# A change to a kernel

A Trainium2 kernel in Tile. Each change is traced through the code before it is run; then its result is given, and at the end why.

## The inputs

From the reference program:

~~~python
D_MODEL = 1024
BATCH = 1
SEQ = 1024
DEPTH = 1
CTX_LEN = 256
GRID_W = 64
ROPE_BASE = 10000.0
NORM_EPS = 1e-6
DA_HEADS = 4
DA_QK_DIM = 64
DA_V_DIM = 2 * DA_QK_DIM
DA_WIDTH = DA_HEADS * DA_V_DIM
Q_BLOCK = 128
GLA_HEADS = 4
GLA_K_DIM = 64
GLA_V_DIM = 128
GLA_WIDTH = GLA_HEADS * GLA_V_DIM
GLA_GATE_RANK = 16
GLA_GATE_TAU = 16.0
GLA_CHUNK = 64
MIX_WIDTH = DA_WIDTH + GLA_WIDTH
IN_PROJ_SIZES = (DA_HEADS * 2 * DA_QK_DIM, DA_HEADS * 2 * DA_QK_DIM, DA_WIDTH,
                 GLA_HEADS * GLA_K_DIM, GLA_HEADS * GLA_K_DIM, GLA_WIDTH, GLA_WIDTH,
                 GLA_GATE_RANK, GLA_GATE_RANK)
IN_PROJ_DIM = sum(IN_PROJ_SIZES)
N_GROUPS = 4
EXPERTS_PER_GROUP = 8
N_EXPERTS = N_GROUPS * EXPERTS_PER_GROUP
TOP_K = 2
EXPERT_HIDDEN = 512
DISPATCH_BLOCK = 128
kernel_name = "hymba_diffattn_gla_hiermoe_dit_block"
_drawn_inputs = setup_inputs
def setup_inputs(seed: int = 0) -> dict:
    key = jax.random.key(seed)
    ks = jax.random.split(key, 24)
    f32 = jnp.float32
    D = D_MODEL
    nrm = lambda k, shape, s: jax.random.normal(k, shape, f32) * s
    gain = lambda k, shape: 1.0 + 0.02 * jax.random.normal(k, shape, f32)
    return {
        "x": nrm(ks[0], (BATCH, SEQ, D), 1.0),
        "c": nrm(ks[1], (BATCH, D), 1.0),
        "ctx": nrm(ks[2], (BATCH, CTX_LEN, D), 1.0),
        "c_ctx": nrm(ks[3], (D,), 1.0),
        "w_ada": nrm(ks[4], (DEPTH, D, 6 * D), 0.5 * D ** -0.5),
        "b_ada": nrm(ks[5], (DEPTH, 6 * D), 0.02),
        "norm_mix_g": gain(ks[6], (DEPTH, D)),
        "norm_ffn_g": gain(ks[7], (DEPTH, D)),
        "w_in": nrm(ks[8], (DEPTH, D, IN_PROJ_DIM), D ** -0.5),
        "da_lambda": nrm(ks[9], (DEPTH, 4, DA_QK_DIM), 0.1),
        "da_subln_g": gain(ks[10], (DEPTH, DA_V_DIM)),
        "gla_gate_w2": nrm(ks[11], (DEPTH, 2, GLA_GATE_RANK, GLA_HEADS * GLA_K_DIM), GLA_GATE_RANK ** -0.5),
        "gla_gate_b": nrm(ks[12], (DEPTH, 2, GLA_HEADS * GLA_K_DIM), 0.1),
        "gla_norm_g": gain(ks[13], (DEPTH, GLA_V_DIM)),
        "w_out": nrm(ks[14], (DEPTH, MIX_WIDTH, D), MIX_WIDTH ** -0.5),
        "router_group_w": nrm(ks[15], (DEPTH, D, N_GROUPS), D ** -0.5),
        "router_group_b": nrm(ks[16], (DEPTH, N_GROUPS), 0.01),
        "router_expert_w": nrm(ks[17], (DEPTH, D, N_EXPERTS), D ** -0.5),
        "router_expert_b": nrm(ks[18], (DEPTH, N_EXPERTS), 0.01),
        "expert_w_gate": nrm(ks[19], (DEPTH, N_EXPERTS, D, EXPERT_HIDDEN), D ** -0.5),
        "expert_w_up": nrm(ks[20], (DEPTH, N_EXPERTS, D, EXPERT_HIDDEN), D ** -0.5),
        "expert_w_down": nrm(ks[21], (DEPTH, N_EXPERTS, EXPERT_HIDDEN, D), EXPERT_HIDDEN ** -0.5),
        "final_norm_g": gain(ks[22], (D,)),
    }
def setup_inputs(seed=0):
    import zlib
    import numpy as np
    out = dict(_drawn_inputs(seed))
    spreads = {}
    factors = {'norm_mix_g': 7.206,
     'norm_ffn_g': 5.058,
     'da_lambda': 8.0,
     'da_subln_g': 35.648,
     'gla_gate_b': 6.14,
     'gla_norm_g': 8.0,
     'router_group_b': 21.824,
     'router_expert_b': 21.643,
     'final_norm_g': 24.199}
    for name, (base, spread) in spreads.items():
        noise = np.random.default_rng([zlib.crc32(name.encode()), seed]).standard_normal(out[name].shape)
        drawn = base * np.exp(spread * noise) if base else spread * noise
        out[name] = jnp.asarray(drawn.astype(out[name].dtype))
    for name, factor in factors.items():
        out[name] = (out[name] * factor).astype(out[name].dtype)
    return out
~~~

## The kernel

This version passes the check below. Parts that the changes do not touch are left out, as marked.

~~~python
import math
import os
from collections import deque
from itertools import count, islice
from contextlib import ExitStack
import numpy as np
import concourse.bass as bass
import concourse.tile as tile
from concourse import mybir
from concourse._compat import with_exitstack
from concourse.masks import make_identity
F32 = mybir.dt.float32
# ... lines 13 to 17 left out
OP = mybir.AluOpType
AX = mybir.AxisListType
PSUM = bass.MemoryType.PSUM
DRAM = bass.MemoryType.DRAM
P = 128
D = 1024
KD = D // P
T = 1024
L = 256
NT = T // P
NL = L // P
NA = NT + NL
TA = T + L
EPS = 1e-6
DH = 4
GH = 4
NE = 32
# ... lines 35 to 37 left out
GROUPS = ((0, 3), (3, 5), (5, 8))
ORDER = [g * 8 + i for i in range(8) for g in range(4)]
NAT = 2
RAW = 1
LAST = 4
FIN = ((0, 1, 2), (3, 4, 5, 6, 7))
AGR = ((0, 4), (4, 4), (8, 2))
GPC = 512
ASTEPS = (("O0", 1), ("Q11", 1), ("C10", 2), ("L10", 2), ("C11", 2), ("L11", 2), ("E01", 1), ("T01", 2), ("M11", 1),
          ("T21", 2), ("C01", 2), ("C21", 2), ("L01", 2), ("S0", 1), ("E11", 1), ("Q00", 0), ("F", 3), ("V0", 2),
# ... lines 48 to 54 stand in the diff
LAM0 = 0.8 - 0.6 * math.exp(0.0)
UNITS = [("q", 256), ("klr", 288), ("v0", 256), ("v1", 256), ("r0", 256), ("r1", 256),
         ("dv0", 256), ("dv1", 256), ("d0", 256), ("d1", 256), ("d2", 256), ("d3", 256)]
UOFF, _o = {}, 0
for _n, _w in UNITS:
    UOFF[_n] = (_o, _w)
    _o += _w
def f32(ap):
    return ap.bitcast(F32)
@with_exitstack
def body(ctx, tc, io, out, dbg=None):
# ... lines 66 to 68 left out
    dram = ctx.enter_context(tc.tile_pool(name="dram", reuse_waits="tile", bufs=1, space=DRAM))
    ident = const.tile([P, P], F32, name="ident")
    make_identity(nc, ident)
    def load_const(name, shape, eng=nc.scalar, src=None):
        t = const.tile(shape, F32, name="c_" + name)
# ... lines 74 to 79 left out
    def rsqrt(pool, ssq, scale, shape, name):
        h, y, t = [pool.tile(shape, F32, name=name + x) for x in ("_h", "_y", "_t")]
        nc.scalar.activation(y, ssq, AF.Ln, scale=scale, bias=eps)
        nc.scalar.activation(y, y, AF.Exp, scale=-0.5)
        nc.vector.tensor_scalar(h, ssq, -0.5 * scale, -0.5 * EPS, op0=OP.mult, op1=OP.add)
# ... lines 85 to 96 left out
    class WeightRing:
        def __init__(self):
# ... lines 99 to 101 left out
            self.src, self.tiles, self.used, self.pools = [], [], 0, []
# ... lines 103 to 112 left out
        def load(self, eng=nc.sync):
            i = len(self.tiles)
            if i < len(self.src):
                src, k = self.src[i], self.src[i].shape[1]
# ... lines 117 to 124 left out
                self.tiles.append(t)
# ... lines 126 to 128 left out
        def rest(self):
            i = len(self.tiles)
            self.tiles.append(None)
# ... lines 132 to 134 left out
        def add(self, pool, n, eng=nc.sync):
            self.pools += [pool] * n
            for _ in range(n):
                self.load(eng)
        def __next__(self):
# ... lines 140 to 142 left out
            return self.tiles[self.used - 1]
# ... lines 144 to 154 left out
    dr_q = [[dram.tile([P, T], F32, name=f"dr_q{h}{s}") for s in range(2)] for h in range(DH)]
# ... lines 156 to 158 left out
    dr_h2 = dram.tile([T, D], F32, name="dr_h2")
    dr_x2 = dram.tile([T, D], F32, name="dr_x2")
    dr_gv = [dram.tile([P, 512], F32, name=f"dr_gv{t}") for t in range(NA)]
    dr_mix = [dram.tile([P, KD - 1, P], F32, name=f"dr_mix{t}") for t in range(NT)]
    class Weave:
        def __init__(self, width, then=None):
            self.now, self.width, self.active, self.queue, self.then = 0.0, width, [], deque(), then
        def add(self, gen):
            self.queue.append(gen)
        def tick(self, dt):
            self.now += dt
            if self.then:
                self.then.tick(dt)
            while self.queue and len(self.active) < self.width:
                self.active.append([self.now, self.queue.popleft()])
            for a in list(self.active):
# ... lines 175 to 180 left out
        def drain(self):
            while self.active or self.queue or self.then and (self.then.active or self.then.queue):
# ... lines 183 to 190 left out
    pp = ip.enter_context(tc.tile_pool(name="pp", reuse_waits="tile", bufs=1, space=PSUM))
# ... lines 192 to 226 left out
            ssqs[t // 2] = ap.tile([P, 2], F32, name="ssq", bufs=3)
# ... lines 228 to 255 left out
    def start_chain():
        ssq = ap.tile([P, 2], F32, name="ssq0", bufs=1)
# ... lines 258 to 290 left out
    with tc.manual_schedule():
# ... lines 292 to 302 left out
        def ada_load():
            i = len(wts)
            if i < 2 * KD:
                wts.append(ap.tile([P, D], F32, name="wada", bufs=DEL["AW"]))
# ... lines 307 to 309 left out
                hi, lo = (ap.tile([P, D], F32R, name=n, bufs=DEL["AB"]) for n in ("wadh", "wadl"))
# ... lines 311 to 382 left out
    side = Weave(DEL["w1"])
# ... lines 384 to 386 left out
        for t0, t1 in ((0, 2), (2, 4), (4, NA)):
# ... lines 388 to 407 left out
    sp = p1s.enter_context(tc.tile_pool(name="p1", reuse_waits="tile", bufs=2))
# ... lines 409 to 495 left out
    def ada_rest():
        ws = []
        def load():
            i = len(ws)
            if i < 8 * KD:
                ws.append(sp.tile([P, 512], F32, name="aw", bufs=3))
# ... lines 502 to 505 left out
        def finish(j):
            acc, brow = accs.pop(j)
            ah = sp.tile([P, 512], F32R, name="ah", bufs=1)
            al = sp.tile([P, 512], F32R, name="al", bufs=1)
            nc.scalar.activation(ah, acc, AF.Copy)
            nc.vector.tensor_tensor(al, acc, f32(ah), op=OP.subtract)
            yield DEL["ar2"]
            ps = pp.tile([P, 512], F32, name="t", bufs=DEL["T"])
            nc.tensor.matmul(ps[:1], ones, ah, start=True, stop=False)
            nc.tensor.matmul(ps[:1], ones, al, start=False, stop=True)
            nc.vector.tensor_tensor(brow, ps[:1], brow, op=OP.add)
            nc.sync.dma_start(dr_mod[:, j * 512:(j + 1) * 512], brow)
            if j // 2 in (1, 2):
                c0 = j % 2 * 512
                orow = sp.tile([P, 512], F32, name="ah", bufs=1)[:1]
                src, dst = brow.rearrange("o (c k) -> o c k", k=KD), orow.rearrange("o (k c) -> o c k", k=KD)
                if j // 2 == 1:
                    nc.vector.tensor_copy(dst, src)
                else:
                    gain = sp.tile([P, 512], F32, name="al", bufs=1)[:1]
                    nc.scalar.dma_start(gain, io["ffn_g"][:, c0:c0 + 512])
                    yield DEL["ar2"]
                    nc.vector.scalar_tensor_tensor(dst, src, 1.0, gain.rearrange("o (c k) -> o c k", k=KD),
                                                   op0=OP.add, op1=OP.mult)
                nc.sync.dma_start(dr_ord[:, (j // 2 - 1) * 1024:j // 2 * 1024].rearrange(
                    "o (k c) -> o k c", k=KD)[:, :, j % 2 * 64:j % 2 * 64 + 64], orow.rearrange("o (k c) -> o k c", k=KD))
# ... lines 532 to 556 left out
    side = Weave(DEL["w2"], late)
    with tc.manual_schedule(engines=COMPUTE):
# ... lines 559 to 570 left out
        sums_ps = pp.tile([P, 512], F32, name="sums", bufs=1)
# ... lines 572 to 589 left out
        for i in range(2):
            for t in range(NT):
                ps = bform(f"r{i}", NL + t)
                gs = sp.tile([P, 256], F32, name="gs")
# ... lines 594 to 617 left out
    gp = gla.enter_context(tc.tile_pool(name="gp", side="right", reuse_waits="tile", bufs=2))
# ... lines 619 to 621 left out
    sp2 = ip.enter_context(tc.tile_pool(name="p2", reuse_waits="tile", bufs=2))
    rope = sp2.tile([P, 2, T], F32, name="rope", bufs=1)
    def output_chain(t):
# ... lines 625 to 631 left out
        gs = gp.tile([P, 512], F32, name="gs")
# ... lines 633 to 650 left out
        A = gp.tile([P, GH, P], F32, name="A", bufs=1)
# ... lines 652 to 657 left out
        ssq = gp.tile([P, GH], F32, name="ssq")
# ... lines 659 to 670 left out
        og = gp.tile([P, GH, P], F32, name="og", bufs=1)
# ... lines 672 to 683 left out
    side = Weave(DEL["w3"], late)
# ... lines 685 to 687 left out
    def evacuate(h, qk, c0, cn, ps):
# ... lines 689 to 692 left out
        if c0:
            rs = slice(c0 - L, c0 - L + cn)
            t1 = sp2.tile([P, 512], F32, name="rt1")
# ... lines 696 to 702 left out
        nc.scalar.activation(hi, src, AF.Copy, scale=sc)
# ... lines 704 to 714 left out
        for i, (qk, c0, cn) in enumerate(chunks):
# ... lines 716 to 752 left out
    def prepare():
# ... lines 754 to 758 left out
        for i in range(2):
            nc.vector.scalar_tensor_tensor(lj, lp[:, 2 * i], 1.0, lp[:, 2 * i + 1], op0=OP.mult, op1=OP.mult,
                                           accum_out=le[:, i:i + 1])
# ... lines 762 to 767 left out
    ring_a = ring_pool.enter_context(tc.tile_pool(name="ring_a", side="right", reuse_waits="tile", bufs=1))
    hs = ExitStack()
    hp_ = [hs.enter_context(tc.tile_pool(name="head0", side="right", reuse_waits="tile", bufs=1))]
# ... lines 771 to 786 left out
    rows_p = ctx.enter_context(tc.tile_pool(name="rows", reuse_waits="tile", bufs=1))
    gt1, gt2, A, B = [rows_p.tile([P, D], F32, name=n) for n in ("r_gt1", "r_gt2", "r_A", "r_B")]
    hp_.append(hs.enter_context(tc.tile_pool(name="head1", side="right", reuse_waits="tile", bufs=1)))
    V = nc.vector
    def iota(t, pattern, base, cm):
        nc.gpsimd.iota(t, pattern=pattern, base=base, channel_multiplier=cm, allow_small_or_imprecise_dtypes=True)
    irow = rows_p.tile([P, P], F32, name="irow")
    idc = rows_p.tile([P, NT], F32, name="idc")
    rev32 = rows_p.tile([P, NE], F32, name="rev32")
    before = rows_p.tile([P, P], BF16, name="before")
# ... lines 797 to 807 left out
    pp = aps.enter_context(tc.tile_pool(name="at_ps", reuse_waits="tile", bufs=1, space=PSUM))
# ... lines 809 to 816 left out
    def split_w_out():
        raws = []
        def load():
            j = len(raws)
            if j < KD:
                raws.append(rawp.tile([P, D], F32, name="raw_o", bufs=2))
                r0 = (j + GH) % KD * P
# ... lines 824 to 841 left out
    def products(t, k, side=None, half=None):
# ... lines 843 to 854 left out
    with tc.tile_pool(name="at1", reuse_waits="tile", bufs=1) as a1, tc.tile_pool(name="at2", reuse_waits="tile", bufs=2) as a2:
        HS = {}
        def load_head(h):
# ... lines 858 to 863 left out
            HS[h] = dict(kst=kst, qst=qst, vs=vs, vr=a2.tile([P, NAT, P], F32, name="vr"),
                         oT=a2.tile([P, T], F32, name="oT"),
                         ssq=a2.tile([P, NT], F32, name="ssq"),
                         on=a2.tile([P, NT, P], F32, name="on"),
# ... lines 868 to 872 left out
        def qk(n, m):
# ... lines 874 to 878 left out
            S = PT[n]["S"][m] = score_tile()
# ... lines 880 to 886 left out
        def expo(n, m):
            d = PT[n]
            d["p"][m] = a2.tile([P, TA], F32, name=f"p{m}", bufs=3 - m)
            nc.scalar.activation(d["p"][m], d["S"][m], AF.Exp, bias=d["nm"][:, m:m + 1],
                                 accum_out=d["sm"][:, m:m + 1])
# ... lines 892 to 915 left out
        def tcopy(n, g):
# ... lines 917 to 921 left out
            nc.scalar.activation(dst[:, :, n % 2 * P:n % 2 * P + P], TP[n, g][:, :bn], AF.Copy)
# ... lines 923 to 939 left out
        def oevac(q):
            h, qp = divmod(q, NT // 2)
            nc.scalar.activation(HS[h]["oT"][:, qp * 256:(qp + 1) * 256], OP_.pop(q)[:, :256], AF.Copy)
# ... lines 943 to 947 left out
        def norms(q):
# ... lines 949 to 951 left out
            for i in range(2):
                qt = 2 * qp + i
                nc.scalar.activation(st["on"][:, qt], TP[q][:, i], AF.Copy, scale=st["rs"][:, qt, 0:1])
                nc.scalar.activation(jk, st["on"][:, qt], AF.Square, accum_out=st["ssq"][:, qt:qt + 1])
        def finish(h):
            st = HS.pop(h)
            on = st["on"]
            r = None
            for r in rsqrt(a2, st["ssq"], 1.0 / P, [P, NT], "n_da"):
                yield
            for qt in range(NT):
                eng = nc.vector if h == DH - 1 and qt % 2 else nc.gpsimd
                eng.tensor_scalar(on[:, qt], on[:, qt], r[:, qt:qt + 1], 1.0, op0=OP.mult, op1=OP.mult)
                yield
            mx = mx3 if h == DH - 1 else a2.tile([P, NT, P], F32, name="oT")
            for qb in range(2):
                yield 1
                pt = pp.tile([P, 4, P], F32, name="w", bufs=2)
                for i in range(4):
                    nc.tensor.transpose(pt[:, i], on[:, qb * 4 + i], ident)
                nc.scalar.activation(mx[:, qb * 4:qb * 4 + 4], pt, AF.Copy, scale=sg)
                yield
            if h < DH - 1:
                for qt in range(NT):
                    nc.sync.dma_start(dr_mix[qt][:, GH + h], mx[:, qt])
        NP = DH * NT // 2
        one = {"K": kappa, "S": combine_v, "O": combine_g}
        two = {"Q": qk, "M": rowmax, "E": expo}
        grp = {"T": transp, "C": tcopy, "L": tlow}
        pair = {"OE": oevac, "F": otrans, "N": norms}
        with tc.manual_schedule():
            load_head(0)
            side = []
            def first_products():
                for t in range(2):
                    mx = a2.tile([P, TA], F32, name="p1", bufs=2)[:, :(KD - 1) * P].rearrange("p (k c) -> p k c", c=P)
                    nc.sync.dma_start(mx, dr_mix[t])
                    mh, ml = [a2.tile([P, NA, P], F32R, name=f"vst{s}")[:, :KD] for s in range(2)]
                    mix_split(t, mx, mh, ml, slice(0, KD - 1))
# ... lines 991 to 998 left out
            def step(s, q):
                if s in pair:
                    pair[s](q)
                    if s == "N" and (q + 1) % (NT // 2) == 0:
                        side.append(finish(q // (NT // 2)))
# ... lines 1004 to 1009 left out
                else:
                    one[s[0]](2 * q + int(s[1]))
# ... lines 1012 to 1019 left out
            def period(k):
                for s, lag in ASTEPS:
                    q = k - lag
                    if s == "F" and k % (NT // 2) == 1 and k < NP:
                        whole_values(k // (NT // 2))
                    if 0 <= q < NP:
                        step(s, q)
                    if side and (not 0 <= q < NP or s[0] in "TCQ" or pe_next[0]):
                        advance(not 0 <= q < NP or s == "C20")
            for k in range(NP + 1):
                if k == 3:
                    constants()
                if k == 4:
                    nc.sync.dma_start(gt1, row_bcast(dr_mod[:, 0:1024], D))
                    nc.sync.dma_start(A, row_bcast(dr_ord[:, 1024:2048], D))
                    nc.sync.dma_start(B, row_bcast(dr_ord[:, 0:1024], D))
# ... lines 1036 to 1040 left out
                if k % (NT // 2) == 3 and k + 1 < NP:
# ... lines 1042 to 1044 left out
        rawp = ring_pool.enter_context(tc.tile_pool(name="raw", side="right", reuse_waits="tile", bufs=1))
# ... lines 1046 to 1049 left out
        for k in range(NP + 1, NP + 1 + max(lag for _, lag in ASTEPS)):
# ... lines 1051 to 1056 left out
    fin = ctx.enter_context(tc.tile_pool(name="fin", reuse_waits="tile", bufs=1))
# ... lines 1058 to 1061 left out
    pk = [fin.tile([P, NT], F32, name=f"pk{k}") for k in range(2)]
# ... lines 1063 to 1065 left out
    rt = rts.enter_context(tc.tile_pool(name="rt", reuse_waits="tile", bufs=1))
    lg = rt.tile([P, NT, 36], F32, name="lg")
    S = fin.tile([P, NT + 1, NE], BF16, name="S")
    V.memset(S[:, 0], 0.0)
    tbs = [fin.tile([P, 3, NE], F32, name=f"tbs{i}") for i in range(2)]
    def empty(tbl, n, tk, pool):
        em = pool.tile([P, n], F32, name="em")
        V.tensor_scalar(em, tbl[:, 0], 0.0, 4096.0, op0=OP.is_equal, op1=OP.mult)
        V.scalar_tensor_tensor(tk, tbl[:, 0], -1.0, em, op0=OP.add, op1=OP.add)
    def spread(ap, m):
        return ap[:, :, None].to_broadcast([P, ap.shape[1], m])
    def group_tile(name, shape, dt=F32, pool=None, n=max(b - a for a, b in GROUPS)):
        return (pool or rt).tile([P, n] + list(shape), dt, name=name)
    def choose(t0, t1, step, tiles):
        n, ts = t1 - t0, slice(t0, t1)
        gm, v1, v2, Es = tiles
        gl, el = lg[:, ts, 0:4], lg[:, ts, 4:36]
        def first_max(src, m, mxv, tag):
            rev = rev32[:, None, NE - m:].to_broadcast([P, n, m])
            pl, eq = group_tile(tag + "p", [])[:, :n], group_tile(tag + "q", [m])[:, :n]
            V.tensor_reduce(mxv, src, AX.X, OP.max)
            if n == 1:
                V.scalar_tensor_tensor(eq[:, 0], src[:, 0], mxv, rev32[:, NE - m:], op0=OP.is_equal, op1=OP.mult)
            else:
                V.tensor_tensor(eq, src, spread(mxv, m), op=OP.is_equal)
                yield step
                V.tensor_tensor(eq, eq, rev, op=OP.mult)
            V.tensor_reduce(pl, eq, AX.X, OP.max)
            yield step
            return pl
        def one_hot(oh, pl, m):
            if n == 1:
                V.tensor_scalar(oh[:, 0], rev32[:, NE - m:], pl, None, op0=OP.is_equal)
            else:
                V.tensor_tensor(oh, rev32[:, None, NE - m:].to_broadcast([P, n, m]), spread(pl, m), op=OP.is_equal)
        og, pen, em = [group_tile(x, d)[:, :n] for x, d in (("og", [4]), ("pen", [4]), ("em", [4, 8]))]
        pl = yield from first_max(gl, 4, gm, "g")
        one_hot(og, pl, 4)
        V.tensor_scalar(pen, og, -1.0, 1e30, op0=OP.add, op1=OP.mult)
        V.tensor_tensor(em, el.rearrange("p t (g e) -> p t g e", g=4), pen[:, :, :, None].to_broadcast([P, n, 4, 8]),
                        op=OP.add)
        yield step
        em = em.rearrange("p t g e -> p t (g e)")
        pl = yield from first_max(em, NE, v1, "a")
        one_hot(E[0][:, ts], pl, NE)
        em2 = group_tile("em2", [NE])[:, :n]
        V.scalar_tensor_tensor(em2, E[0][:, ts], -3e30, em, op0=OP.mult, op1=OP.add)
        yield step
        pl = yield from first_max(em2, NE, v2, "b")
        one_hot(E[1][:, ts], pl, NE)
        V.tensor_tensor(Es, E[0][:, ts], E[1][:, ts], op=OP.add)
# ... lines 1117 to 1131 stand in the diff
                V.scalar_tensor_tensor(jk, E[k][:, t], 1.0, pos[:, t - t0], op0=OP.mult, op1=OP.mult,
                                       accum_out=pk[k][:, t:t + 1])
            yield step
    def group_tiles():
        gm, v1, v2 = [group_tile(x, []) for x in ("gm", "am", "bm")]
        return gm, v1, v2, group_tile("Es", [NE], BF16), [group_tile(f"ids{k}", [NE], F32R) for k in range(2)]
    def pos_rows(n):
        return shared[0][:, :n * NE].rearrange("p (t e) -> p t e", e=NE)
# ... lines 1140 to 1159 stand in the diff
        ts = slice(t0, t1)
        last = t1 == NT
        step, late = DEL["g0"], 0.0 if last else DEL["g1"]
        def til(name, shape, dt=F32, pool=None):
            return group_tile(name, shape, dt, pool)[:, :n]
        def b3(ap, m):
            return ap[:, :, None].to_broadcast([P, n, m])
        gl = lg[:, ts, 0:4]
        places = [(k, t) for k in range(2) for t in range(t0, t1)]
# ... lines 1169 to 1175 stand in the diff
            gm, v1, v2, Es, ids = group_tiles()
            gm, v1, v2, Es = part(0, n, (gm, v1, v2, Es))
            ids = part(0, n, ids)
            yield from choose(t0, t1, step, (gm, v1, v2, Es))
            sums(t0, t1, Es)
            yield late
            yield from place(t0, t1, step, Es, ids, pos_rows(n))
        tb = rp.tile([P, 512], F32, name="tb")[:, :3 * NE].rearrange("p (q e) -> p q e", e=NE)
        ohs = {}
        def table(out, operands, kt):
            nc.tensor.matmul(out, ohs[kt], operands[kt[0]][:, kt[1] - t0], start=(kt == places[0]),
                             stop=(kt == places[-1]))
        def add(q):
            if g:
                V.tensor_tensor(tbs[g % 2][:, q], tb[:, q], tbs[(g - 1) % 2][:, q], op=OP.add)
            else:
                V.tensor_copy(tbs[g % 2][:, q], tb[:, q])
        for k, t in places:
            ohs[k, t] = oh[:, k * n + t - t0] if last else rt.tile([P, P], F32R, name="oh", bufs=6)
            if not last or t == t1 - 1:
                V.tensor_scalar(ohs[k, t], irow, pk[k][:, t:t + 1], None, op0=OP.is_equal)
            if last:
                table(tb[:, 0], ids, (k, t))
            yield step
        if last:
            sums(t1 - 1, t1, Es[:, n - 1:])
        else:
            yield late
            for kt in places:
                table(tb[:, 0], ids, kt)
        gd, gw = til("gd", [4], pool=fin), til("gw", [], pool=fin)
        V.tensor_tensor(gd, gl, b3(gm, 4), op=OP.subtract)
        nc.scalar.activation(gd, gd, AF.Exp)
        dv, w1, w2 = [til(x, [], pool=fin) for x in ("dv", "w1", "w2")]
        V.tensor_tensor(dv, v2, v1, op=OP.subtract)
        nc.scalar.activation(dv, dv, AF.Exp)
        add(0)
        vals = [til(f"val{k}", [2, NE], F32R, pool=fin) for k in range(2)]
        def gates():
            V.tensor_reduce(gw, gd, AX.X, OP.add)
            V.tensor_scalar(w1, dv, 1.0, None, op0=OP.add)
            V.reciprocal(gw, gw)
            yield step
            V.reciprocal(w1, w1)
            V.tensor_tensor(w1, w1, gw, op=OP.mult)
            yield step
            V.tensor_tensor(w2, w1, dv, op=OP.mult)
            yield step
            for k, w in ((0, w1), (1, w2)):
                V.tensor_copy(wp[k][:, 0, ts], w)
                V.tensor_tensor(wp[k][:, 1, ts], w, f32(wp[k][:, 0, ts]), op=OP.subtract)
                yield step
                for q in range(2):
                    V.tensor_tensor(vals[k][:, :, q], E[k][:, ts], b3(f32(wp[k][:, q, ts]), NE), op=OP.mult)
                yield step
            yield late
            tg = shared[1] if last else tb.rearrange("p q e -> p (q e)")[:, NE:]
# ... lines 1233 to 1240 left out
        if last:
            empty(tbs[g % 2], NE, tok, rt)
            rest.append(gates())
        else:
            yield step
            yield from gates()
    def counts():
        yield from rest[0]
        V.tensor_tensor(wsl, tbs[0][:, 1], tbs[0][:, 2], op=OP.add)
        tot = shared[1][:, 2 * NE:3 * NE]
# ... lines 1251 to 1253 left out
        xi, xf = fin.tile([P, NE], I32, name="xi"), fin.tile([P, NE], F32, name="xf")
        further(xi, xf)
        V.tensor_reduce(xf[:, 0:1], xf, AX.X, OP.add)
        V.tensor_scalar(xf[:, 1:2], xf[:, 0:1], 1.0, None, op0=OP.min)
        V.tensor_copy(nx, xf[:, 0:2])
    def further(xi, xf):
        V.tensor_scalar(xi, cnt, -1.0, None, op0=OP.add)
        V.tensor_scalar(xi, xi, 7, None, op0=OP.arith_shift_right)
# ... lines 1262 to 1268 stand in the diff
    def x_load(t):
        xs[t] = o2.tile([P, D], F32, name="x2")
        nc.sync.dma_start(xs[t], io["x"][t * P:(t + 1) * P])
    def mix_load(t):
        mxs[t] = o2.tile([P, KD - 1, P], F32, name="mx", bufs=1)
        nc.sync.dma_start(mxs[t], dr_mix[t])
    def mix_chain(t):
        mx = mxs.pop(t)
        mixs[t] = mh, ml = [o2.tile([P, KD, P], F32R, name=n) for n in ("mh", "ml")]
        nc.scalar.activation(mh[:, :KD - 1], mx, AF.Copy)
        nc.scalar.activation(mh[:, KD - 1], mx3[:, t], AF.Copy)
        yield DEL["m0"]
        nc.vector.tensor_tensor(ml[:, :KD - 1], mx, f32(mh[:, :KD - 1]), op=OP.subtract)
        nc.vector.tensor_tensor(ml[:, KD - 1], mx3[:, t], f32(mh[:, KD - 1]), op=OP.subtract)
    def router_weights():
        pt = w0.tile([P, 512], F32, name="w")
        nc.tensor.transpose(pt[:, :24], mrows, ident[:24, :24])
        mc = o2.tile([P, 3, KD], F32, name="mc", bufs=1)
        nc.vector.tensor_copy(mc, pt[:, :24].rearrange("p (i k) -> p i k", i=3))
        nc.vector.scalar_tensor_tensor(mc[:, 0], mc[:, 0], 1.0, mc[:, 2], op0=OP.add, op1=OP.mult)
        one = o2.tile([1, P], F32, name="one", bufs=1)
        nc.gpsimd.memset(one, 1.0)
        yield 0.5
        pc = w1.tile([P, 512], F32, name="w")
        for k in range(KD):
            nc.tensor.matmul(pc[:1, :36], mc[:, 1, k:k + 1], rw[:, k, :36], start=(k == 0), stop=(k == KD - 1))
        cr = o2.tile([1, 36], F32, name="cr", bufs=1)
        nc.vector.tensor_copy(cr, pc[:1, :36])
        nc.vector.tensor_tensor(rw[:, :, :36], rw[:, :, :36], mc[:, 0, :, None].to_broadcast([P, KD, 36]), op=OP.mult)
        yield 0.5
        pt = w0.tile([P, 512], F32, name="w")
        nc.tensor.matmul(pt[:, :36], one, cr, start=True, stop=True)
        nc.vector.tensor_tensor(rb, pt[:, :36], rb, op=OP.add)
    def norm_chain(t):
        last = t == NT - 1
        x2, y = xs[t], ys[t]
        h2 = o2.tile([P, D], F32, name="h2")
        hk, xk = h2.rearrange("p (k c) -> p c k", k=KD), x2.rearrange("p (c k) -> p c k", k=KD)
        xT = o2.tile([P, KD, P], F32, name="xT", bufs=1)
        ssq = o2.tile([P, 1], F32, name="ssq")
        def transpose(hb):
            pt = wps[hb].tile([P, 4, P], F32, name="w")
            for b in range(4):
                k = hb * 4 + b
                nc.tensor.transpose(pt[:, b], x2[:, k * P:(k + 1) * P], ident)
            nc.scalar.activation(xT[:, hb * 4:hb * 4 + 4], pt, AF.Copy)
        def gain(c):
            hv, Av = [v.rearrange("p (k c) -> p k c", k=KD)[:, :, c] for v in (h2, A)]
            nc.vector.tensor_tensor(hv, hv, Av, op=OP.mult)
        if last:
            sq2 = o2.tile([P, 1], F32, name="sq2", bufs=1)
            for n in range(2):
                while n and not ended:
                    yield 0.1
                c = slice(n * 512, n * 512 + 512)
                nc.vector.tensor_tensor(x2[:, c], y[n], x2[:, c], op=OP.add)
                if n == 0:
                    nc.scalar.activation(hk[:, :64], xk[:, :64], AF.Copy)
                    yield DEL["h0"]
# ... lines 1328 to 1367 stand in the diff
            nc.vector.tensor_tensor(h2, h2, A, op=OP.mult)
            if t + 2 < NT:
                x_load(t + 2)
            yield DEL["n2"]
            nc.vector.tensor_tensor(h2, h2, B, op=OP.add)
            nc.sync.dma_start(dr_h2[t * P:(t + 1) * P], h2)
    side = Weave(8)
    with tc.manual_schedule():
# ... lines 1376 to 1384 left out
        weights.add(ring_m, DEL["rm"])
        next(chains[1])
        aps.close()
        y0, w0, rp, y1, w1 = [ops.enter_context(tc.tile_pool(name=n, reuse_waits="tile", bufs=1, space=PSUM))
                              for n in ("op_y0", "op_w0", "op_r", "op_y1", "op_w1")]
        yps, wps = (y0, y1), (w0, w1)
# ... lines 1391 to 1393 left out
        shared.append(rp.tile([P, 512], F32, name="pos"))
        rp.tile([P, 512], F32, name="tb")
        side.active = [[0.0, router_weights()], [DEL["c0"], chains[0]], [DEL["c1"], chains[1]]]
        for t in range(2, NT):
# ... lines 1398 to 1402 left out
            else:
# ... lines 1404 to 1408 left out
                ended.append(t)
# ... lines 1410 to 1413 left out
            if t in (3, 4):
                weights.add(ring_m, (RING[2] - DEL["rm"] + t - 3) // 2)
# ... lines 1416 to 1420 left out
        while side.active or side.queue:
            side.tick(DEL["dr"])
        for _ in route(len(GROUPS) - 1):
# ... lines 1424 to 1427 left out
    dbg("h2", dr_h2)
# ... lines 1429 to 1431 left out
    with tc.tile_pool(name="ring_c", reuse_waits="tile", bufs=1) as ring_c, \
            tc.tile_pool(name="ex", reuse_waits="tile", bufs=2) as ex, \
            tc.tile_pool(name="ex_ps", reuse_waits="tile", bufs=2, space=PSUM) as pp:
        XH, HT = {}, {}
        def scatter(y, idx):
            return nc.gpsimd.indirect_dma_start(out=dr_x2, out_offset=bass.IndirectOffsetOnAxis(ap=idx, axis=0),
                                                in_=y, in_offset=None, bounds_check=T - 1, oob_is_err=False,
                                                       compute_op=OP.add)
        def gather(e):
            o = ORDER[e]
            nc.gpsimd.indirect_dma_start(out=xgb[e % 3], out_offset=None, in_=dr_h2,
                                         in_offset=bass.IndirectOffsetOnAxis(ap=tok[:, o:o + 1], axis=0),
                                         bounds_check=T - 1, oob_is_err=False)
        def tokens(e):
# ... lines 1446 to 1449 left out
            for hb in range(2):
# ... lines 1451 to 1453 left out
                hs = slice(hb * 4, hb * 4 + 4)
                nc.scalar.activation(xh[:, hs], pt, AF.Copy)
                nc.vector.tensor_tensor(xl[:, hs], pt, f32(xh[:, hs]), op=OP.subtract)
        def halves(raw):
            hi, lo = [ex.tile([P, D], F32R, name=n, bufs=HB) for n in ("hi", "lo")]
            nc.scalar.activation(hi, raw, AF.Copy)
            nc.vector.tensor_tensor(lo, raw, f32(hi), op=OP.subtract)
            return [(hi[:, c * 512:(c + 1) * 512], lo[:, c * 512:(c + 1) * 512]) for c in range(2)]
        def split():
            return [part for raw in next(weights) for part in halves(raw)]
        def up(ps, e, kk, part):
            xh, xl = XH[e]
            mm3(ps, ((xh[:, kk], xl[:, kk]), part), kk == 0, kk == KD - 1)
        def activate(e, g, u):
            sg = ex.tile([P, HID], F32, name="sg", bufs=1)
            nc.scalar.activation(sg, g, AF.Silu)
            if e == NE - 1:
                nc.scalar.preload_act_table_set("natural_log_exp_and_others")
                inv.append(inverse(0, 4))
# ... lines 1473 to 1476 left out
        def hidden(e):
# ... lines 1478 to 1483 left out
            nc.scalar.activation(th, pt[:, :PARTS], AF.Copy)
            nc.vector.tensor_tensor(tl, pt[:, :PARTS], f32(th), op=OP.subtract)
            nc.scalar.activation(tf, pt[:, PARTS:], AF.Copy)
# ... lines 1487 to 1506 left out
        def result(e):
            return rows_p.tile([P, D], F32, name=("r_A", "r_B", "r_gt1")[e % 3])
        def give(e):
# ... lines 1510 to 1517 left out
            for other in scats[-3:]:
                tc.declare_no_dep(s, other, reason="tokens of another group")
            for same in scats[-4:-3] or stores:
# ... lines 1521 to 1541 left out
        ssq = fin.tile([P, NT + LAST], F32, name="ssq_f")
# ... lines 1543 to 1566 left out
        with tc.manual_schedule():
# ... lines 1568 to 1573 left out
            shared.insert(1, pp.tile([P, 2, 512], F32, name="y").rearrange("p a b -> p (a b)"))
# ... lines 1575 to 1641 left out
    with tc.For_i(0, again, 1):
        with tc.tile_pool(name="ov", reuse_waits="tile", bufs=1) as ov, \
                tc.tile_pool(name="ov_ps", reuse_waits="tile", bufs=1, space=PSUM) as op_:
            def til(name, shape, dt=F32):
                return ov.tile([P] + list(shape), dt, name="ov" + name)
            with tc.For_i(0, n_extra, 1) as it:
# ... lines 1648 to 1677 left out
                for k in range(2):
# ... lines 1679 to 1686 left out
                    v2 = til("v2", [NT, 4], F32R)
# ... lines 1688 to 1690 left out
                    for t in range(NT):
                        oh = til("oh", [P], F32R)
# ... lines 1693 to 1744 left out
        with tc.tile_pool(name="fn", reuse_waits="tile", bufs=1) as fn:
# ... lines 1746 to 1751 left out
            for t in range(NT):
# ... lines 1753 to 1755 left out
                ssq = fn.tile([P, 1], F32, name="ssq")
# ... lines 1757 to 1763 left out
def layout(inputs):
# ... lines 1765 to 1782 left out
    w2, gb = a["gla_gate_w2"][0], a["gla_gate_b"][0]
# ... lines 1784 to 1807 left out
    pos = np.stack([tt // 64, tt % 64]).astype(np.float32)
# ... lines 1809 to 1841 left out
~~~

## The check

Each version is built for the chip and then run in the instruction-level simulator with its race detector on. The run must end, and the outputs must be finite and agree with the reference within bounds. A version can fail by a data race, a semaphore race, a deadlock, NaN or inf, wrong values, a read of memory that it has not written, or a refusal by the build. The simulator fills memory that was never written with NaN and refuses most reads of bytes that still belong to an earlier tile. Tile gives a tile its slot at its first write; tiles of one tag take their slots in the order in which the code first writes them, while other ready work may be reordered; a deadlock over slots is found when the kernel is built.

## Change 1, to the kernel above

~~~diff
--- before.py
+++ after.py
@@ -48,7 +48,7 @@
           ("M00", 0), ("Q10", 0), ("N", 3), ("T00", 1), ("V1", 2), ("K1", 1), ("E00", 0), ("C00", 1), ("O1", 1),
           ("V2", 2), ("V3", 2), ("M10", 0), ("E10", 0), ("Q01", 0), ("L00", 1), ("S1", 1), ("OE", 2), ("T20", 1),
           ("C20", 1), ("K0", 0), ("T10", 1), ("M01", 0), ("T11", 1))
-DEL = {'dr': 0.89, 'g1': 3.34, 'c0': 1.1, 'c1': 9.3, 'g0': 0.45, 'm0': 5.54, 'n0': 2.7, 'n1': 3.57, 'n2': 0.28, 'n3': 2.7, 'o00': 12.61, 'rm': 4, 'k6': 0.1, 'k7': 0.65, 'o6': 0.2, 'o7': 1.06, 'gs': 0.72, 'e0': 5.89, 'e1': 3.24, 'NP': 6, 'ACC': 3, 'G': 2, 'T': 2, 'p0': 7.8, 'p1': 0.84, 'p2': 0.56, 'k0': 1.66, 'k1': 0.84, 'k3': 1.5, 'k4': 1.27, 'k5': 0.1, 'r0': 0.84, 'r1': 0.85, 'r2': 5.86, 'q0': 3.72, 'o0': 0.52, 'o1': 0.55, 'o2': 3.04, 'o3': 1.18, 'o4': 0.1, 'o5': 3.24, 'ln': 1.63, 'ar': 1.15, 'ar1': 0.91, 'ar2': 1.84, 'w1': 2, 'w2': 5, 'w3': 1, 'AW': 4, 'AB': 2, 'pf': 2.55, 'h0': 1.2, 'h1': 1.8, 'pg': 1.05, 'ph': 0.6}
+DEL = {'dr': 0.89, 'g1': 3.34, 'c0': 1.1, 'c1': 9.3, 'g0': 0.45, 'm0': 5.54, 'n0': 2.7, 'n1': 3.57, 'n2': 0.28, 'n3': 2.7, 'o00': 12.61, 'rm': 4, 'k6': 0.1, 'k7': 0.65, 'o6': 0.2, 'o7': 1.06, 'gs': 0.72, 'e0': 5.89, 'e1': 3.24, 'NP': 6, 'ACC': 3, 'G': 2, 'T': 2, 'p0': 7.8, 'p1': 0.84, 'p2': 0.56, 'k0': 1.66, 'k1': 0.84, 'k3': 1.5, 'k4': 1.27, 'k5': 0.1, 'r0': 0.84, 'r1': 0.85, 'r2': 5.86, 'q0': 3.72, 'o0': 0.52, 'o1': 0.55, 'o2': 3.04, 'o3': 1.18, 'o4': 0.1, 'o5': 3.24, 'ln': 1.63, 'ar': 1.15, 'ar1': 0.91, 'ar2': 1.84, 'w1': 2, 'w2': 5, 'w3': 1, 'AW': 4, 'AB': 2, 'pf': 2.55, 'h0': 1.2, 'h1': 1.8, 'h2': 1.8, 'h3': 2.7, 'g2': 0.2, 'pg': 1.05, 'ph': 0.6}
 COMPUTE = {mybir.EngineType.PE, mybir.EngineType.Activation, mybir.EngineType.DVE, mybir.EngineType.Pool}
 UORDER = ("v0", "v1", "klr", "r0", "r1", "q", "dv0", "dv1", "d0", "d1", "d2", "d3")
 EARLY = "QMEKSO"
@@ -1117,15 +1117,13 @@
     def sums(t0, t1, Es):
         for t in range(t0, t1):
             V.tensor_tensor(S[:, t + 1], S[:, t], Es[:, t - t0], op=OP.add)
-    def place(t0, t1, step, Es, ids, pos, then=()):
+    def place(t0, t1, step, Es, ids, pos):
         ts = slice(t0, t1)
         nc.tensor.matmul(pos, ones_b, S[:, ts], start=True, stop=False)
         nc.tensor.matmul(pos, before, Es, start=False, stop=True)
         for k in range(2):
             V.tensor_tensor(ids[k], E[k][:, ts], spread(idc[:, ts], NE), op=OP.mult)
         yield step
-        for f in then:
-            f()
         for k in range(2):
             for t in range(t0, t1):
                 jk = rt.tile([P, NE], F32, name="jk", bufs=2)
@@ -1140,20 +1138,19 @@
     def part(a, b, tiles):
         return [x[:, a:b] for x in tiles]
     early = []
-    def route_early():
+    def route_early(t):
         t0, t1 = GROUPS[-1]
-        gm, v1, v2, Es, ids = tiles = group_tiles()
-        early.append(tiles)
-        n = t1 - t0 - 1
-        yield from choose(t0, t1 - 1, DEL["g0"], part(0, n, (gm, v1, v2, Es)))
-        sums(t0, t1 - 1, Es)
-        yield from place(t0, t1 - 1, DEL["g0"], Es[:, :n], part(0, n, ids), pos_rows(n + 1)[:, :n])
-        oh = rows_p.tile([P, KD, P], F32R, name="r_gt1")
-        early.append(oh)
+        if not early:
+            early.append(group_tiles())
+            early.append(rows_p.tile([P, KD, P], F32R, name="r_gt1"))
+        (gm, v1, v2, Es, ids), oh = early
+        i, n, step = t - t0, t1 - t0, DEL["g2"]
+        yield from choose(t, t + 1, step, part(i, i + 1, (gm, v1, v2, Es)))
+        sums(t, t + 1, Es[:, i:i + 1])
+        yield step
+        yield from place(t, t + 1, step, Es[:, i:i + 1], part(i, i + 1, ids), pos_rows(n)[:, i:i + 1])
         for k in range(2):
-            for t in range(n):
-                V.tensor_scalar(oh[:, k * (n + 1) + t], irow, pk[k][:, t0 + t:t0 + t + 1], None, op0=OP.is_equal)
-                yield DEL["g0"]
+            V.tensor_scalar(oh[:, k * n + i], irow, pk[k][:, t:t + 1], None, op0=OP.is_equal)
     def route(g):
         t0, t1 = GROUPS[g]
         n = t1 - t0
@@ -1169,7 +1166,7 @@
         if last:
             gm, v1, v2, Es, ids = early[0]
             yield from choose(t1 - 1, t1, step, part(n - 1, n, (gm, v1, v2, Es)))
-            yield from place(t1 - 1, t1, step, Es[:, n - 1:], part(n - 1, n, ids), pos_rows(n)[:, n - 1:], finals)
+            yield from place(t1 - 1, t1, step, Es[:, n - 1:], part(n - 1, n, ids), pos_rows(n)[:, n - 1:])
             oh = early[1]
             places.sort(key=lambda x: x[1] == t1 - 1)
         else:
@@ -1262,7 +1259,7 @@
         V.tensor_scalar(xf, xi, 0.0, None, op0=OP.max)
     o2s = ExitStack()
     o2 = o2s.enter_context(tc.tile_pool(name="op", reuse_waits="tile", bufs=2))
-    xs, mxs, shared, stores, scats, rest, ended, finals = {}, {}, [], [], [], [], [], []
+    xs, mxs, shared, stores, scats, rest, ended = {}, {}, [], [], [], [], []
     def after(inst, other):
         tc.add_manual_dep(inst, other.name, mybir.DependencyInfo(mybir.DependencyClass.Sync,
                                                                  mybir.DependencyReason.DATA))
@@ -1328,40 +1325,43 @@
                     gain(slice(0, 64))
                     yield DEL["h1"]
                 transpose(n)
-                nc.scalar.activation(y[n], x2[:, c], AF.Square, accum_out=sq2 if n else ssq)
-            nc.scalar.activation(hk[:, 64:], xk[:, 64:], AF.Copy)
+                if n:
+                    nc.vector.scalar_tensor_tensor(y[n], x2[:, c], 1.0, x2[:, c], op0=OP.mult, op1=OP.mult,
+                                                   accum_out=sq2)
+                else:
+                    nc.scalar.activation(y[n], x2[:, c], AF.Square, accum_out=ssq)
             nc.vector.tensor_tensor(ssq, ssq, sq2, op=OP.add)
         else:
             nc.vector.tensor_tensor(x2, y[:, :D], x2, op=OP.add)
-            yield DEL["n0"]
+            yield DEL["n0"] if t < NT - 2 else DEL["h2"]
             stores.append(nc.sync.dma_start(dr_x2[t * P:(t + 1) * P], x2).ins)
             for hb in range(2):
                 transpose(hb)
             nc.scalar.activation(h2 if t < 2 else y[:, :D], x2, AF.Square, accum_out=ssq)
-        yield DEL["n1"]
+        yield DEL["n1"] if t != NT - 2 else DEL["h3"]
         pr = (shared[0] if shared else wps[0].tile([P, 512], F32, name="w"))[:, 384:]
         for k in range(KD):
             nc.tensor.matmul(pr, xT[:, k], rw[:, k], start=(k == 0), stop=(k == KD - 1))
         for i, r in enumerate(rsqrt(o2, ssq, 1.0 / D, [P, 1], "n2")):
+            if last and i == 0:
+                nc.scalar.activation(hk[:, 64:], xk[:, 64:], AF.Copy)
             if last or i % 2:
                 yield DEL["n2"]
         nc.vector.scalar_tensor_tensor(lg[:, t], pr[:, :36], r, rb, op0=OP.mult, op1=OP.add)
         for g, (_, t1) in enumerate(GROUPS):
             if t1 == t + 1 < NT:
                 side.add(route(g))
-        if t == NT - 2:
-            side.add(route_early())
+        if GROUPS[-1][0] <= t < NT - 1:
+            side.add(route_early(t))
         if last:
+            gain(slice(64, P))
+            nc.vector.scalar_tensor_tensor(h2, h2, r, B, op0=OP.mult, op1=OP.add)
+            nc.sync.dma_start(dr_h2[t * P:(t + 1) * P], h2)
             for b in xgb:
                 nc.scalar.activation(b.rearrange("p (a c) -> p a c", c=P), irow[:, None].to_broadcast([P, KD, P]),
                                      AF.Copy, scale=0.0)
             stores.append(nc.sync.dma_start(dr_x2[t * P:(t + 1) * P], x2).ins)
             weights.add(ring_b, NB)
-            def finish():
-                gain(slice(64, P))
-                nc.vector.scalar_tensor_tensor(h2, h2, r, B, op0=OP.mult, op1=OP.add)
-                nc.sync.dma_start(dr_h2[t * P:(t + 1) * P], h2)
-            finals.append(finish)
         else:
             nc.scalar.activation(hk, xk, AF.Copy, scale=r)
             yield DEL["n3"]
~~~

### Trace

**Step 1. The hunks.**
- `DEL` gains `h2` 1.8, `h3` 2.7, `g2` 0.2.
- `place` loses `then`.
- `route_early(t)` handles one tile per call: `rt` tags `gm`, `am`, `bm`, `Es`, `ids0`, `ids1`; `r_gt1`; `S`; PSUM bank `pos`.
- `route(2)` drops `finals`, and the list goes.
- `norm_chain`: the second square of tile 7 moves to VectorE with output `y[1]`. The `hk[:, 64:]` copy moves into the `rsqrt` loop. Tile 6 takes new delays. `route_early` is added at t = 5 and t = 6. The last gain, bias and `dr_h2` store move out of `finish`.

**Step 2. Indices of the early route.** `GROUPS[-1]` is (5, 8), so `5 <= t < 7` gives two calls. For t = 5, i = 0, and `oh` rows are 0 and 3. For t = 6, i = 1, and rows are 1 and 4. Tile 7's rows 2 and 5 are written in `route(2)` under `t == t1 - 1`. The reader uses `oh[:, k * n + t - t0]` with n = 3, so rows 0 to 5 all have a writer. `pos_rows(3)[:, i:i+1]` gives columns 0-31 and 32-63, and tile 7 takes 64-95. These stay clear of the logits at 384.

**Step 3. One-tile shapes.** `choose(t, t+1)` has n = 1 and takes the `scalar_tensor_tensor` branch, as the last tile's call did. `ids` slices are [P, 1, 32], matching `E[k][:, ts]`. `Es[:, i:i+1]` feeds both `sums` and the `before` matmul. Shapes agree.

**Step 4. PSUM bits in `pos`.** Could `start=True` for one column block spoil another group? The Trainium skill's PSUM page says that it clears the bank's bits and not its data. Each `pos` pair is issued with no yield between its matmuls, and the eight logit matmuls likewise. No partial sum is open when another starts.

**Step 5. The second square on VectorE.** Output `y[1]` is fp32 PSUM, which VectorE may write. Both inputs are the same `x2` slice in SBUF, so they start in one quadrant. `sq2` is written by `accum_out` before `tensor_tensor(ssq, ssq, sq2)`. The previous reader of `y[1]` is the add into `x2` on the same engine, and Tile tracks that pair. Legal.

**Step 6. The moved copy and tail.** `hk[:, 64:]` is written at i == 0, inside a loop whose body runs because r is used after it. `gain(slice(64, P))` comes later in code and covers the same c range of `h2`. The first 64 were copied and scaled at n == 0. Then `h2 * r + B` and the store follow. Every byte of `h2` has a writer before its read, and no other value is lost by dropping `finals`.

**Step 7. `r_gt1`.** Its first write comes in `route_early(5)`, after `place`. The reads of `gt1` stand in left-out lines of the output-weight split. The old code took this slot one tile later, and those readers cannot be listed here. Open, with no sign of a fault.

**Step 8. `S[:, 5]`.** `route_early(5)` reads it in `sums(5, 6)`; `route(1)` writes it in `sums(3, 5)`. `choose` with n = 2 yields twice in each of three `first_max` calls, plus twice more: 8 × 0.45 = 3.6 after `route(1)` starts. `route(1)` is added at t = 4 and the early route at t = 5, one whole tile of products later. 3.6 is well inside that distance.

**Step 9. The `rt` slots shared by `route(1)` and `route_early(5)`.** `group_tile` passes no `bufs` and `rt` has `bufs=1`. Both routes call `group_tiles()`, so `gm`, `am`, `bm`, `Es` and `ids` of both live in one slot each. The early route's first VectorE write is `V.tensor_reduce(mxv, src, AX.X, OP.max)` into `gm`, with no yield before it.

When does `route(1)` last use its own? Its `ids` are read by `table(tb[:, 0], ids, kt)`, then `V.tensor_tensor(gd, gl, b3(gm, 4), ...)` and `V.tensor_tensor(dv, v2, v1, ...)`. The yields before them are 3.6 in `choose`, 3.34 for `late`, 0.45 + 2 × 0.45 in `place`, 4 × 0.45 over `places`, and 3.34 for the second `late`. The sum is 13.43.

**Step 10. How far apart do the two start?** `norm_chain(4)` and `norm_chain(5)` use the same `n0`, `n1`, `n2` delays, so the distance is one tile's ticks. The tick arguments are left out. As matmul work, a tile has 8 k blocks, two halves and three products if `mm3` does what its name says. That is 48 matmuls of 512 columns at about 0.216 µs, or 10.4 µs, with transposes and router products perhaps adding one or two. This is an estimate of the clock, but it lies below 13.43. Before the change the distance was two tiles, about 21, which covered 13.43.

**Step 11. What follows if the early route comes first.** The code then writes the new `gm` before `route(1)` reads the old one. Under `tc.manual_schedule()` VectorE keeps that order. The new write waits for the old tile's release, the release needs the later `gd` subtraction, and that sits behind the write on the same strict FIFO queue. This is a cycle over a slot. Separate handles do not help, because one slot serves both.

**Step 12. Other pairs.** `route_early(6)` reuses the handles in `early`, on other rows, and takes no new `gm` slot. With steps of 0.2 the first early call is done long before it. The scratch tags `gp`, `gq`, `og`, `em` of `route(1)` end by 3.6, before the early route begins. Its `pos` reads end at 8.29, also before it. Only the long-lived group tiles overlap.

**Step 13. Weighing.** Indices, shapes, bits and the moved tail close. The one place where the change removes a margin is the single-buffered group tiles: 13.43 of delays now has to fit in one tile period of roughly 10 to 12.5. The unseen tick sizes keep this from being certain. If it fails, the build should meet a slot deadlock before any value is computed. The forecast leans to a deadlock.

Verdict before the run: it deadlocks (chance of passing: 42 in 100).

### Result

The version deadlocked.

~~~text
DeadlockException: Deadlock detected!
Tile ring0_9158 (needed by I-9159, InstDMACopy from kernel.py::123) is waiting for a slot of tag 'ring0' (without tag= or offset=, a tile's tag is its name) of pool 'ring_a' (bufs=1); all of that tag's slots are held by ring0_5386.
Tile gm_8765 (needed by I-8777, InstTensorReduce from kernel.py::1086) is waiting for a slot of tag 'gm' (without tag= or offset=, a tile's tag is its name) of pool 'rt' (bufs=1); all of that tag's slots are held by gm_8603.
If the tiles on a line above must be live at the same time, raise bufs= for their tag or give some of them another tag.
  line 1838, in kernel: with _tile.TileContext(nc) as tc:
~~~

## Trying a fix

Steps 9 to 11 found it: `gm_8603` is `route(1)`'s tile and `gm_8765` is `route_early(5)`'s, in the one `gm` slot of `rt`; `I-8777` is its first `tensor_reduce`. The `ring0` line likely follows. A repair can order the hand-over; waiting takes no SBUF, unlike extra tags.

~~~diff
--- before.py
+++ after.py
@@ -1138,7 +1138,9 @@
     def part(a, b, tiles):
         return [x[:, a:b] for x in tiles]
-    early = []
+    early, routed = [], []
     def route_early(t):
         t0, t1 = GROUPS[-1]
+        while len(routed) < len(GROUPS) - 1 + t - t0:
+            yield 0.1
         if not early:
             early.append(group_tiles())
@@ -1152,4 +1154,5 @@
         for k in range(2):
             V.tensor_scalar(oh[:, k * n + i], irow, pk[k][:, t:t + 1], None, op0=OP.is_equal)
+        routed.append(t)
     def route(g):
         t0, t1 = GROUPS[g]
@@ -1206,4 +1209,5 @@
         dv, w1, w2 = [til(x, [], pool=fin) for x in ("dv", "w1", "w2")]
         V.tensor_tensor(dv, v2, v1, op=OP.subtract)
+        routed.append(g)
         nc.scalar.activation(dv, dv, AF.Exp)
         add(0)
~~~

`route_early(5)` now waits for two entries, the second added after `route(1)`'s last reads of `ids`, `gm`, `v1` and `v2`; `Es` is read earlier still. `route_early(6)` waits for three, so the two cannot interleave on the scratch tags. The queue is drained before `route(2)`, so every wait ends. No space is added. The risk is a second fault behind this one, such as the earlier `r_gt1` write. Chance of passing: 83 in 100.

The patched version passed the check.

The run confirms that ordering the hand-over ends the deadlock, under the check and not on a chip. The patch cures the fault: a new `gm` is now written after the last reads of the old one. It gives up the overlap of `route_early(5)` with the part of `route(1)` that comes before its `dv` subtraction. The two `routed.append` lines were not tested apart. `route(1)` still takes the same tags from `route(0)` with only delays between them; a wait would suit there too. That the second entry follows the last reads also rests on lines 1233 to 1240 of `route`, which are left out. Ordering is not the only possible repair: the message itself names more slots or other tags.

## Why change 1 failed

The rule that decides the case is in `group_tile`: it passes no `bufs`, and `rt` has `bufs=1`, so each name is one slot for every group.

In the passing kernel `route_early` was added at t = 6, two tiles after `route(1)`. The extra tile of products let `route(1)` finish reading; no wait in the code ensured it.

On a chip. The build stops while the instructions are being ordered, so no program exists and nothing reaches a chip.

On a chip. The build stops while the instructions are being ordered, so no program exists and nothing reaches a chip.

The trace in hindsight. The forecast was right, and steps 9 to 11 decided it. Step 10 rested on left-out tick arguments and an assumed `mm3`; the result agrees with its estimate, but does not measure it.

Step 12 is too wide where it lets all the long-lived group tiles overlap. The last read of `Es` in `route(1)` is the `before` matmul, at 3.6 + 3.34 = 6.94, which is inside one tile by the estimate of step 10. The tiles at risk are `gm`, `am`, `bm` and the two `ids`. The figure of 8.29 for the `pos` reads counts the yield after the last of them, which stands at 7.84; the conclusion of step 12 about `pos` is the same.

Step 7's doubt over `r_gt1` was not settled by the failure. The patched version still writes that tile first in `route_early(5)`, though after a wait, and passed. The trace did not foresee the `ring0` line.

To carry over. When two generators take tiles of the same single-slot tags and a change moves their starts or delays, sum the older one's yields up to its last use of each tile. Compare the sum with the new distance between the two starts plus the younger one's yields up to its first write of that tag.
